# A change to a kernel

A Trainium2 kernel in raw Bass. Each change is traced through the code before it is run; then its result is given, and at the end why.

## The inputs

From the reference program:

~~~python
D_MODEL = 1024
BATCH = 1
SEQ = 512
DEPTH = 1
CTX_LEN = 256
GRID_W = 64
ROPE_THETA = 10000.0
NORM_EPS = 1e-6
Q_BLOCK = 128
A_HEADS = 4
A_HEAD_DIM = 64
A_WIDTH = A_HEADS * 2 * A_HEAD_DIM
B_HEADS = 8
B_NOPE = 64
B_ROPE = 32
B_VDIM = 64
B_Q_RANK = 256
B_KV_RANK = 128
B_WIDTH = B_HEADS * B_VDIM
MIX_WIDTH = A_WIDTH + B_WIDTH
IN_WIDTH = 3 * A_WIDTH + B_Q_RANK + B_KV_RANK + B_ROPE
SPLIT_POINTS = (A_WIDTH, 2 * A_WIDTH, 3 * A_WIDTH, 3 * A_WIDTH + B_Q_RANK,
                3 * A_WIDTH + B_Q_RANK + B_KV_RANK)
FFN_HIDDEN = -(-8 * D_MODEL // (3 * 256)) * 256
DEPTH_2 = 2
HEAD_DIM = 64
A_HEADS_2 = 8
A_KV_HEADS = 2
NB_KH_MAX = 8
NB_KW = 16
C_HEADS = 16
C_KV_HEADS = 2
C_WINDOW = 128
D_FF = 2816
CONV_W = 3
LN_EPS = 1e-5
RMS_EPS = 1e-6
NEG = -1e30
DN_ALPHA = (2 * DEPTH_2) ** 0.25
DN_BETA = (8 * DEPTH_2) ** -0.25
N_EVEN = (DEPTH_2 + 1) // 2
N_ODD = DEPTH_2 // 2
A_Q = A_HEADS_2 * HEAD_DIM
A_KV = A_KV_HEADS * HEAD_DIM
B_W = B_HEADS * HEAD_DIM
def setup_inputs(seed=0):
    out = dict(first_inputs(seed))
    for name, value in second_inputs(seed + 1).items():
        if name != "x":
            out[name + "_2"] = value
    return out
def setup_inputs(seed=0):
    import zlib
    import numpy as np
    out = dict(_drawn_inputs(seed))
    spreads = {}
    factors = {'b_ada': 4.52,
     'q_a_norm': 8.0,
     'kv_a_norm': 8.0,
     'w_q_up': 2.722,
     'diff_lambda': 4.334,
     'diff_subln': 6.333,
     'ctx_2': 5.414,
     'ada_b_2': 5.933,
     'ev_q_gain_2': 8.0,
     'ev_k_gain_2': 8.0,
     'ev_rpb_2': 8.0,
     'od_sink_2': 8.0,
     'ffn_conv_b_2': 8.0}
    for name, (base, spread) in spreads.items():
        noise = np.random.default_rng([zlib.crc32(name.encode()), seed]).standard_normal(out[name].shape)
        drawn = base * np.exp(spread * noise) if base else spread * noise
        out[name] = __import__('jax').numpy.asarray(drawn.astype(out[name].dtype))
    for name, factor in factors.items():
        out[name] = (out[name] * factor).astype(out[name].dtype)
    return out
~~~

## The kernel

This version passes the check below. Parts that the changes do not touch are left out, as marked.

~~~python
import math
from contextlib import ExitStack
import numpy as np
import concourse.bass as bass
from concourse import mybir
F32 = mybir.dt.float32
F32R = mybir.dt.float32r
ALU = mybir.AluOpType
ACT = mybir.ActivationFunctionType
AX = mybir.AxisListType
P = 128
D = 1024
# ... lines 13 to 18 left out
LAT, CTX, ALL = (2, 3, 4, 5), (0, 1), (0, 1, 2, 3, 4, 5)
# ... lines 20 to 42 left out
    def up(self, key=0):
        self.n += self.unit
        self.at[key] = self.n
        return self.sem, self.unit
# ... lines 47 to 51 left out
    def wait_ge(self, sem, value):
        if value > self.had.get(sem.name, 0):
            self.had[sem.name] = value
            self.e.wait_ge(sem, value)
class Count:
    def wait_ge(self, *a, **k):
        return self
# ... lines 59 to 87 left out
class Kit:
# ... lines 89 to 97 left out
        for L in (1, 2):
# ... lines 99 to 113 left out
        self.PS = ctx.enter_context(nc.psum_tensor("PS", [P, 8, 512], F32))
        self.att, self.split_att, self.ff = [], [], []
        for L in range(3):
# ... lines 117 to 147 left out
        self.x_in, self.ring_in, self.ada_in, self.gate_in = sigs("x_in", 6), sigs("ring_in", 6), sigs("ada_in", 2), sigs("gate_in", 4)
# ... lines 149 to 159 left out
        self.pe_proj = sig("pe_proj")
        self.pe_turn = sig("pe_turn")
        self.pe_score = sig("pe_score")
# ... lines 163 to 166 left out
        self.pe_wout = sig("pe_wout")
        self.pe_up = sig("pe_up")
        self.pe_down = sig("pe_down")
        self.pe_end = sig("pe_end")
# ... lines 171 to 187 left out
        self.dv_turned = sig("dv_turned")
        self.dv_bias = sig("dv_bias")
        self.dv_max = sig("dv_max")
        self.dv_p = sig("dv_p")
        self.dv_ptc = sig("dv_ptc")
# ... lines 193 to 195 left out
        self.dv_yg = sig("dv_yg")
# ... lines 197 to 205 left out
        self.dv_wolo = sig("dv_wolo")
        self.dv_xl = sig("dv_xl")
# ... lines 208 to 216 left out
        self.ac_plain = sig("ac_plain")
        self.ac_turned = sig("ac_turned")
        self.ac_exp = sig("ac_exp")
        self.ac_ptc = sig("ac_ptc")
        self.ac_sink = sig("ac_sink")
        self.ac_inv = sig("ac_inv")
        self.ac_out = sig("ac_out")
        self.ac_cat = sig("ac_cat")
# ... lines 225 to 231 left out
        self.ac_xh = sig("ac_xh")
# ... lines 233 to 251 left out
    def x(self, tt):
        return self.X[:, tt * 1024:(tt + 1) * 1024]
# ... lines 254 to 258 left out
    def ring(self, L, slot, a, b):
        m, o = (self.STG, slot) if slot < 2 else (self.att[L]["RB"], slot - 2)
        return m[:, o * 2048:o * 2048 + a * b].rearrange("p (a b) -> p a b", a=a)
# ... lines 262 to 278 left out
    def out_weights(self, L, n, h):
        m, o = (self.split_att[L]["REG"], 2048 + 4096 * h) if n else (self.split_att[L]["RB"], 4096 * h)
        return [m[:, x:x + 2048].rearrange("p (a b) -> p a b", a=4) for x in (o, o + 2048)]
    def residue(self, L, i):
# ... lines 283 to 289 stand in the diff
        return v.rearrange("p (c r) -> p r c", r=8) if (L, vec) == (1, 0) else v
    def turned_from(self, L, vec, c, n):
# ... lines 292 to 340 left out
    def latents(self):
        return (self.LOW[:, 0:1024].rearrange("p (c t) -> p c t", c=2), self.LOW[:, 1024:1792],
                self.LOW[:, 1792:1984].rearrange("p (c t) -> p c t", c=6))
    def reg(self, L, a, b, c=None):
# ... lines 345 to 393 left out
        _, g, h, c0, n = q
# ... lines 395 to 401 left out
        for _, tts in GROUPS[L]:
# ... lines 403 to 453 left out
WOUT_TT = [LAT, LAT + CTX, LAT]
# ... lines 455 to 469 left out
            return i
    return None
# ... lines 472 to 478 stand in the diff
    rest = range(2, len(WOUT_TT[L]))
    return [(0, 0), (1, 0), (0, 1), (1, 1)] + [(i, n) for i in rest for n in range(2)]
def out_place(i):
    return (0, 1, 2, 0, 1, 0)[i]
def out_place_before(i):
    return {3: 0, 4: 1, 5: 3}[i]
def out_made(L):
    n = len(WOUT_TT[L])
    return [[x for x in range(3, n) if out_place_before(x) == i] for i in range(n)]
def out_split(L, p):
    i = p - 11 if L == 0 else p // 2 - 2 if p % 2 == 0 else -1
    return (i // 2, i % 2) if 0 <= i < 4 else None
def ada_steps(p):
    return 2 if p == 0 else 1 if p <= 14 else 0
def turned_ahead(L, vec):
    return (L, vec) in ((1, 1), (2, 0))
def has_turn(L, u):
# ... lines 496 to 498 left out
def sync_program(k, e, w):
# ... lines 500 to 522 left out
    def step(bg, n=1):
        for _ in range(n):
            next(bg, None)
# ... lines 526 to 559 left out
        kind, c0, n, _ = PROJ[0][0]
# ... lines 561 to 569 left out
    for tt in LAT:
# ... lines 571 to 584 left out
    for L in (1, 2):
# ... lines 586 to 599 left out
def tensor_program(k, e, w):
    PS, ident, ones = k.PS, k.ident, k.ones
    rot = {"set": list(range(8)), "n": 0}
    freed = [[] for _ in range(8)]
# ... lines 604 to 611 left out
    def take(key):
        b = claim(key)
        bank_free(b)
        return b
# ... lines 616 to 654 left out
    def step(bg, n=1):
        for _ in range(n):
            next(bg, None)
    def turn_x(L, vec, tts, cs=range(8)):
# ... lines 659 to 691 left out
    def turn(L, u, kind, tt):
        base = scratch(L, u)
        if kind == "b":
            if tt >= 2:
                w.wait_ge(*k.ac_plain((L, u, "cq")))
                b = take(("cq", u))
                for i in range(2):
                    m = e.transpose(PS[:, b, i * P:(i + 1) * P], k.X[:, base + i * P:base + (i + 1) * P], ident)
                m.then_inc(*k.pe_turn.up(("cq", u)))
                freed[b] = [k.dv_turned(("cq", u))]
            w.wait_ge(*k.ac_plain((L, u, "ckv")))
            b = take(("turn", L, u))
            e.transpose(PS[:, b, 0:P], k.X[:, base + 512:base + 640], ident).then_inc(*k.pe_turn.up((L, u)))
            freed[b] = [k.dv_turned((L, u))]
            return
        w.wait_ge(*tile_done(k, L, u, kind, tt))
        b = take(("turn", L, u))
        for i in range(1 if kind == "kva" else 4):
            m = e.transpose(PS[:, b, i * P:(i + 1) * P], k.X[:, base + i * P:base + (i + 1) * P], ident)
        m.then_inc(*k.pe_turn.up((L, u)))
        freed[b] = [k.dv_turned((L, u)) if turned_by_dve(L, u) else k.ac_turned((L, u))]
# ... lines 713 to 728 left out
    def project(L):
# ... lines 730 to 732 left out
        for pi, (kind, c0, n, tts) in enumerate(PROJ[L]):
            parts = [[x.rearrange("p (a b) -> p a b", a=4) for x in k.weights(L, h, n)] for h in range(2)]
            pairs = unit_pairs(L, pi)
            for pair in pairs:
# ... lines 737 to 759 left out
                for h in range(2):
                    wh, wl = parts[h]
# ... lines 762 to 794 left out
    def keys_ready(L):
        us = [u for u, *_ in UNITS[L] if has_turn(L, u)]
        w.wait_ge(*k.ac_turned((L, [u for u in us if not turned_by_dve(L, u) and UNITS[L][u][2] != "b"][-1])))
        w.wait_ge(*k.dv_turned((L, [u for u in us if turned_by_dve(L, u) or UNITS[L][u][2] == "b"][-1])))
# ... lines 799 to 801 left out
            w.wait_ge(*s)
# ... lines 803 to 809 stand in the diff
        def score(self, mm):
            n = self.n
            S = k.scores(self.name, n)
            self.n += 1
            if n >= 2:
                w.wait_ge(*k.ac_exp((self.name, n - 2)))
            for c, width, l, r in mm:
                m = e.matmul(S[:, c:c + width], l, r, start=True, stop=True)
            m.then_inc(*k.pe_score.up((self.name, n)))
        def turn(self, i, at, ready):
            T = PS[:, 4:6, :].rearrange("p b n -> p (b n)")
            Pt = k.att[0]["HT"][:, at * 768:(at + 1) * 768]
# ... lines 822 to 829 stand in the diff
                self.item[("turned", h)] = i
        def out_pair(self, p, n_p, vs):
# ... lines 832 to 834 left out
            for s in freed[b]:
                w.wait_ge(*s)
            for j in range(2):
                w.wait_ge(*k.ac_ptc((self.name, 2 * p + j)))
                w.wait_ge(*k.dv_ptc((self.name, 2 * p + j)))
# ... lines 840 to 843 left out
                                 start=c == 0, stop=c == 5)
# ... lines 845 to 852 stand in the diff
        def __init__(self, name, L, n_p, n_pt):
            self.name, self.n_p, self.n_pt, self.HT = name, n_p, n_pt, k.att[L]["HT"]
        def free(self, b):
            for s in freed[b]:
# ... lines 857 to 872 left out
        def turn(self, i, ready):
            Pt = k.a_place(2 * i)
            w.wait_ge(*ready)
            self.free(6)
            self.free(7)
            for c in range(6):
                for r in range(2):
                    q = slice(64 * r, 64 * r + 64)
                    m = e.transpose(PS[:, 6 + r, 64 * c:64 * c + 64], Pt[q, c * P:(c + 1) * P], ident[q, q])
            m.then_inc(*k.pe_pt.up((self.name, i)))
            freed[6] = [k.ac_ptc((self.name, i))]
            freed[7] = [k.ac_ptc((self.name, i))]
# ... lines 885 to 887 left out
        def out_one(self, i, v):
            pt = self.turned_p(i)
            w.wait_ge(*k.ac_ptc((self.name, i)))
            if i:
                w.wait_ge(*k.ac_out((self.name, i - 1)))
            for c in range(6):
                m = e.matmul(k.result(self.name, i), pt[:, c * P:(c + 1) * P], v(c), start=c == 0, stop=c == 5)
            m.then_inc(*k.pe_out.up((self.name, i)))
            freed[7].append(k.ac_out((self.name, i)))
    def full_mm(l, kt):
        return [(0, 512, l, kt[:, 0:512]), (512, 256, l, kt[:, 512:768])]
    def woven_pairs(L, items):
# ... lines 900 to 903 left out
        def score(p):
            it = items[p]
            big = it["nk"] > 512
            for b in range(it["bank"], it["bank"] + (3 if big else 2)):
                free(b)
            for j, c, n, q, kt in it["mm"]:
                if big and j == 1 and c < it["nk"] - 512:
                    w.wait_ge(*k.pe_side((L, p)))
                m = e.matmul(k.pair_scores(it, j)[:, c:c + n], q, kt, start=True, stop=True)
                if big and j == 0 and c >= 512:
                    m.then_inc(*k.pe_side.up((L, p)))
            m.then_inc(*k.pe_score.up((L, p)))
            if big:
                for b in range(3):
                    freed[b] = [k.ac_exp((L, p, 0)), k.ac_exp((L, p, 1))]
            else:
                for j in range(2):
                    freed[it["bank"] + j] = [k.ac_exp((L, p, j))]
        def turn(p, u):
            unit = turned_units(items[p])[u]
            for r in range(2):
                free(5 + r)
            for i, (j, o) in enumerate(unit):
                w.wait_ge(*k.ac_exp((L, p, j)))
                for r in range(2):
                    q = slice(64 * r, 64 * r + 64)
                    m = e.transpose(PS[:, 5 + r, 64 * i:64 * i + 64], k.p_place(L, p, j)[q, o:o + P], ident[q, q])
            m.then_inc(*k.pe_pt.up((L, p, u)))
            freed[5], freed[6] = [k.ac_ptc((L, p, u))], [k.dv_ptc((L, p, u))]
# ... lines 933 to 953 left out
        for i in range(N + 2):
            if i < N:
                score(i)
            if i >= 2:
                if len(turned_units(items[i - 2])) > 1:
                    turn(i - 2, 1)
                inverse(i - 2)
                result(i - 2)
            if 1 <= i <= N:
                turn(i - 1, 0)
    def pairs(a, items, bg):
        flat = [(p, j) for p in range(len(items)) for j in range(2)]
# ... lines 966 to 1005 stand in the diff
        for c in cs:
            if c < banks:
                b = take(("fx", L, f, c))
            else:
                b = k.bank[("fx", L, f, c)] = k.bank[("fx", L, f, c - banks)]
                for s in freed[b]:
# ... lines 1012 to 1017 left out
    def ffn(L, bg):
# ... lines 1019 to 1066 left out
        def up(pi, gi, wh, wl):
            T = len(groups[gi][1]) * P
            for j in range(2):
                b = take(("up", L, pi, gi, j))
                out = PS[:, b, 0:T] if L == 1 else PS[:, b, :].rearrange("p (f t) -> p f t", f=2)
                for c in range(8):
                    w.wait_ge(*k.dv_wlo((L, pi, c // 4)))
                    m = three(out, wh, wl, j, c, k.fed_group(L, "HH", gi, c), k.fed_group(L, "HL", gi, c))
                m.then_inc(*k.pe_up.up((L, pi, gi, j)))
            up_freed(pi, gi)
        def down(pi, gi, tt, b, c, units, us):
            wh, wl = k.split(L, pi)
# ... lines 1079 to 1091 left out
        for pi, q in enumerate(plan):
            us = chunks[q[1]]
            if q[0] == "up":
                wh, wl = k.split(L, pi)
# ... lines 1096 to 1162 left out
    first_heads = PairAtt("A", 0, 6, 2)
    row_banks = [[take(("row", j, h)) for h in range(2)] for j in range(2)]
    for j in range(2):
        freed[row_banks[j][0]], freed[row_banks[j][1]] = [k.ac_row(j)], [k.dv_row(j)]
# ... lines 1167 to 1178 left out
    rot["set"], rot["n"] = [6, 7], 0
    bg = ada(1, 4)
    step(bg, 8)
# ... lines 1182 to 1197 stand in the diff
        w.wait_ge(*(k.ac_plain(("up", n)) if q else k.dv_bank(("up", n))))
        b = take(("turn", "up", n))
        o = (n % 3) * 640
        for h in range(4):
            m = e.transpose(PS[0:96, b, h * P:(h + 1) * P], k.X[:, o + 96 * h:o + 96 * h + 96], ident)
        m.then_inc(*k.pe_turn.up(("up", n)))
        freed[b] = [k.dv_turned(("up", n)) if n % 2 else k.ac_turned(("up", n))]
    def turn_cat(tt):
        w.wait_ge(*k.dv_sub(("cat", tt)))
        b = take(("cat", tt))
        for i in range(4):
# ... lines 1209 to 1242 stand in the diff
        for hp in range(2):
            for tt in LAT:
# ... lines 1245 to 1252 stand in the diff
    e.drain().then_inc(*k.pe_end.up(("wo", 0)))
    ffn(0, ada(4, 10))
    e.drain().then_inc(*k.pe_end.up(("ff", 0)))
    for L in (1, 2):
        project(L)
        rot["set"], rot["n"] = [6, 7], 0
# ... lines 1259 to 1261 left out
        e.drain().then_inc(*k.pe_end.up(("att", L)))
        bg = ada(10, 16) if L == 1 else ada(16, 17)
        w_out(L, bg if L == 1 else iter(()))
        e.drain().then_inc(*k.pe_end.up(("wo", L)))
# ... lines 1266 to 1305 left out
    _, pi, kind, tt = UNITS[L][u]
# ... lines 1307 to 1346 left out
def layer1_items(k):
# ... lines 1348 to 1364 left out
        if tt in (3, 4):
# ... lines 1366 to 1373 left out
    def context(hp, part):
        mm = []
        for tt in CTX:
# ... lines 1377 to 1398 left out
        for tt in (3, 2, 4, 5):
# ... lines 1400 to 1421 left out
def layer0_items(k):
    out = []
    for g in range(2):
        QB, KB, VB = b_views(k, g)
        for hp in range(2):
            for tt in LAT:
                hs = (2 * hp, 2 * hp + 1)
                mm = []
# ... lines 1430 to 1451 left out
    return (L, pi) in ((0, 26), (1, 7))
# ... lines 1453 to 1461 left out
    return tt in LAT[1:3]
# ... lines 1463 to 1476 left out
def vector_program(k, e, w):
    PS, X = k.PS, k.X
# ... lines 1479 to 1536 left out
    def step(bg, n=1):
        for _ in range(n):
            next(bg, None)
# ... lines 1540 to 1551 left out
    def turn_x(L, vec, cs=range(8)):
# ... lines 1553 to 1618 left out
            e.tensor_scalar(k.latents()[1][:, tt * P:(tt + 1) * P], k.ps(("turn", L, u))[:, 0:P], k.cols("kvn"), None,
                            ALU.mult).then_inc(*k.dv_turned.up((L, u)))
# ... lines 1621 to 1623 left out
            src = k.ps(("turn", L, u))[:, 0:nch * P].rearrange("p (c t) -> p c t", c=nch)
# ... lines 1625 to 1630 left out
        ps, base = k.ps(("proj", L, u)), scratch(L, u) if has_turn(L, u) else 0
# ... lines 1632 to 1680 left out
    def project(L, bg=iter(())):
# ... lines 1682 to 1756 left out
    def mix(i):
# ... lines 1758 to 1763 left out
        e.tensor_scalar(rho, r2, ta, k.NLT[:, 0:1], ALU.mult, ALU.mult).then_inc(*k.dv_rstd.up(("A", i, "rho")))
        w.wait_ge(*k.dv_rstd(("A", i, "rho")))
        e.scalar_tensor_tensor(out=pa, in0=pb, scalar=rho, in1=pa, op0=ALU.mult, op1=ALU.add).then_inc(*k.dv_p.up(("A", i)))
    def pt_tail(name, L, n, nkt, n_p, n_pt):
        if nkt <= 4:
            return
        o = (n_p + n % n_pt) * 768
        w.wait_ge(*k.pe_pt((name, n, 1)))
        if n >= n_pt:
            w.wait_ge(*k.pe_out((name, (n - n_pt) // 2)))
        e.tensor_copy(k.att[L]["HT"][:, o + 512:o + nkt * P], PS[:, k.turned_banks(name) + 1, 0:nkt * P - 512]).then_inc(*k.dv_ptc.up((name, n)))
    def out_weights_low(L, n, h, i):
        hi, lo = k.out_weights(L, n, h)
        x = slice(2 * i, 2 * i + 2)
# ... lines 1778 to 1783 stand in the diff
        for p, it in enumerate(items):
            for j in range(2):
                if n >= 3:
                    pt_tail(name, L, n - 3, items[(n - 3) // 2]["nkt"], 5, 3)
                w.wait_ge(*k.pe_score((name, n)))
# ... lines 1789 to 1791 left out
                n += 1
# ... lines 1793 to 1801 stand in the diff
        def largest_of(p, j):
            it = items[p]
            S, low = k.pair_scores(it, j), k.pair(p, "low", j, it["nq"], 2)
            w.wait_ge(*k.pe_score((L, p)))
            if it["bias"]:
                h, o = it["bias"][j], bias_columns(it["tt"])
                w.wait_ge(*k.nb_in[h % 4](h))
                m = lowest(S, bias_table(k, h)[:, o:o + 512], -NEG, low)
# ... lines 1810 to 1869 left out
    def rms(key, tt, ready, gain=None, src=None):
# ... lines 1871 to 1919 left out
    def split_up(L, pi):
# ... lines 1921 to 1925 left out
        for i, x in enumerate((slice(0, half), slice(half, a * b))):
            w.wait_ge(*k.ac_whi((L, pi, i)))
            e.tensor_tensor(lo[:, x], raw[:, x], hi[:, x].bitcast(F32), ALU.subtract).then_inc(*k.dv_wlo.up((L, pi, i)))
    def w_out(L, bg):
        last = len(WOUT_TT[L]) - 1
        def after(tt):
            if L == 0:
# ... lines 1933 to 1945 stand in the diff
            w.wait_ge(*k.old_in[tt](("wo", L)))
# ... lines 1947 to 1949 left out
            w.wait_ge(*k.old_lg_in[1](("f", 1)))
# ... lines 1951 to 1959 stand in the diff
        if L == 2:
            regain(0)
            regain(1)
        for i, tt in enumerate(WOUT_TT[L]):
            if i == last:
                turn_mid(L, 0)
            if i and (L == 0 or i == last):
                after(WOUT_TT[L][i - 1])
            if i == last:
                split_up(L, 0)
            for n in range(2):
                gi, slot = 0 if tt >= 2 else 2, (2 * i + n) % 4
                y = k.att[L]["REG"][:, 13568 + 512 * slot:14080 + 512 * slot]
                w.wait_ge(*k.pe_wout((L, tt) if n else (L, tt, 0)))
                for s in k.g_made(L, 2, int(tt < 2)):
                    w.wait_ge(*s)
                e.tensor_tensor(y, k.ps(("wo", L, tt, n)), k.G[:, gi * 1024 + n * 512:gi * 1024 + (n + 1) * 512],
                                ALU.mult).then_inc(*k.dv_yg.up(("wo", L, tt, n)))
                if L == 0:
                    w.wait_ge(*k.dv_yg(("wo", L, tt, n)))
                    w.wait_ge(*k.old_in[tt](("wo", L)))
                    old = k.kept(tt)[:, n * 512:(n + 1) * 512]
                    e.tensor_tensor(old, old, y, ALU.add).then_inc(*k.dv_x.up(("wo", L, tt, n)))
                else:
                    w.wait_ge(*k.dv_yg(("wo", L, tt, n)))
                    w.wait_ge(*k.old_in[tt](("wo", L)))
                    w.wait_ge(*k.pe_wout((L, tt)))
# ... lines 1987 to 1989 left out
                    e.scalar_tensor_tensor(out=k.x(tt)[:, n * 512:(n + 1) * 512], in0=old, scalar=ALPHA, in1=y, op0=ALU.mult,
                                           op1=ALU.add).then_inc(*k.dv_x.up(("wo", L, tt, n)))
# ... lines 1992 to 1998 stand in the diff
                regain(i + 2)
            step(bg, (1, 2, 1, 0)[i] if L == 0 else int(i < 4))
        if L == 0:
            after(LAT[-1])
    def ffn(L, bg):
        F, plan, chunks, groups = k.ff[L], PLAN[L], CHUNKS[L], GROUPS[L]
# ... lines 2005 to 2098 left out
                    ps = [k.ps(("up", L, pi, gi, j)) for j in range(2)]
# ... lines 2100 to 2183 left out
    for tt in CTX:
# ... lines 2185 to 2207 left out
    bg = ada(1, 4)
# ... lines 2209 to 2220 left out
    def cat_sum(i):
        w.wait_ge(*k.ac_sq(("cat", i)))
        e.tensor_reduce(ss[:, 4 * i:4 * i + 4], heads(k.att[0]["HT"][:, 512 * i:512 * i + 512], 4), AX.X,
                        ALU.add).then_inc(*k.dv_sum.up(("cat", i)))
    def cat_scaled(i):
        cat = heads(k.x(LAT[i])[:, 0:512], 4)
        w.wait_ge(*k.dv_rstd("cat"))
        e.tensor_tensor(cat, cat, bc_in(sr[:, 4 * i:4 * i + 4], 128), ALU.mult).then_inc(*k.dv_sub.up(("cat", LAT[i])))
    def turned_up(n):
        g, i, _ = up_unit(n)
        QB, KB, VB = b_views(k, g)
        if n % 2 == 0:
            return
        w.wait_ge(*k.pe_turn(("up", n)))
        src = k.ps(("turn", "up", n))[0:96, :].rearrange("p (c t) -> p c t", c=4)
        if i < 4:
# ... lines 2237 to 2250 stand in the diff
        if i < 4:
# ... lines 2252 to 2269 stand in the diff
    step(bg, 100)
    e.drain().then_inc(*k.dv_end.up(("wo", 0)))
    ffn(0, ada(4, 10))
    e.drain().then_inc(*k.dv_end.up(("ff", 0)))
    for L in (1, 2):
# ... lines 2275 to 2277 left out
        w.wait_ge(*k.pe_proj((L, UNITS[L][-1][0])))
        w.wait_ge(*k.row_in())
        w.wait_ge(*k.pe_turn((L, last_turn(L))))
        for tt in ALL if L == 1 else LAT:
# ... lines 2282 to 2284 left out
        bg = ada(10, 16) if L == 1 else ada(16, 17)
# ... lines 2286 to 2289 left out
def scalar_program(k, e, w):
    t, PS, X = k.t, k.PS, k.X
    def copy(dst, src, scale=None):
        if scale is None:
            return e.activation(dst, src, ACT.Copy)
        return e.activation(dst, src, ACT.Copy, scale=scale)
# ... lines 2296 to 2298 left out
    def rms(key, tt, square, ready, src=None):
        for s in ready:
            w.wait_ge(*s)
        e.activation(square, k.x(tt) if src is None else src, ACT.Square, accum_out=k.small("rms", tt, 0)).then_inc(*k.ac_sq.up(key))
# ... lines 2303 to 2313 left out
        e.activation(k.turned_in(L, vec, c, n), k.turned_from(L, vec, c, n), ACT.Identity, bias=sh[:, c:c + 1],
                     scale=sc[:, c:c + 1]).then_inc(*k.ac_ht.up((L, vec, c)))
# ... lines 2316 to 2320 left out
    def turn_x(L, vec, cs=range(8)):
# ... lines 2322 to 2335 left out
        hi, _ = k.weights(L, h, n)
# ... lines 2337 to 2347 left out
        copy(dst, k.ps(("turn", L, u))[:, 0:nch * P].rearrange("p (c t) -> p c t", c=nch), scale).then_inc(*k.ac_turned.up((L, u)))
# ... lines 2349 to 2356 left out
        ps, base = k.ps(("proj", L, u)), scratch(L, u) if has_turn(L, u) else 0
# ... lines 2358 to 2451 left out
    def power(name, L, n, nk, at, sign=1.0):
        w.wait_ge(*k.dv_max((name, n | 1 if name == "A" else n)))
        dst = k.a_place(n) if name == "A" else k.att[L]["HT"][:, at * 768:at * 768 + nk]
        e.activation(dst, k.scores(name, n)[:, 0:nk], ACT.Exp, bias=k.small("att", n),
                     scale=sign, accum_out=k.small("att", n, 1)).then_inc(*k.ac_exp.up((name, n)))
    def out_weights_high(L, n, h, i):
# ... lines 2458 to 2466 stand in the diff
            o = (5 + n % 3) * 768
            w.wait_ge(*k.pe_pt(("B", n, 0)))
            if n >= 3:
                w.wait_ge(*k.pe_out(("B", (n - 3) // 2)))
            copy(k.att[0]["HT"][:, o:o + 512], PS[:, 4, 0:512]).then_inc(*k.ac_ptc.up(("B", n)))
        def result(p):
            it = items[p]
            w.wait_ge(*k.pe_out(("B", p)))
            copy(k.x(it["tt"])[:, it["col"] * P:(it["col"] + 1) * P], k.result("B", p)).then_inc(*k.ac_out.up(("B", p)))
        for p, it in enumerate(items):
            for j in range(2):
                n = 2 * p + j
                if n >= 3:
                    pt_head(n - 3)
                if n >= 5:
                    w.wait_ge(*k.pe_pt(("B", n - 5, 1)))
                power("B", 0, n, it["nk"], n % 5)
            if n >= 5:
# ... lines 2485 to 2493 stand in the diff
        items = items_of(k, L)
        N = len(items)
        def turned_p(p, u):
# ... lines 2497 to 2502 left out
            copy(*half_turned(k, L, p, it, u, 0)).then_inc(*k.ac_ptc.up((L, p, u)))
# ... lines 2504 to 2538 left out
    def turn_mid(L, f):
# ... lines 2540 to 2547 left out
        def high(c):
            w.wait_ge(*(k.dv_y(("fx", L, f, c)) if c % 2 else k.ac_y(("fx", L, f, c))))
            copy(k.fed(L, "HH", f, c), k.fed_work(L, f, c)).then_inc(*k.ac_hi.up(("fx", L, f, c)))
# ... lines 2551 to 2565 left out
    def split_up(L, pi):
# ... lines 2567 to 2569 left out
        hi, _ = k.split_place(L, pi, a * b)
# ... lines 2571 to 2573 left out
        else:
            w.wait_ge(*(k.pe_wout((L, WOUT_TT[L][-1], 0)) if pi < 2 else k.split_done(L, pi - 2)))
        w.wait_ge(*k.ring_in[pi % 2](("ff", L, pi)))
        for i, x in enumerate((slice(0, half), slice(half, a * b))):
            if gated(L, pi):
                w.wait_ge(*k.dv_wg((pi, i)))
            copy(hi[:, x], raw[:, x]).then_inc(*k.ac_whi.up((L, pi, i)))
    def w_out(L):
        last = len(WOUT_TT[L]) - 1
        def norm(tt):
            if L == 0:
                o = 1024
# ... lines 2586 to 2609 stand in the diff
                norm(WOUT_TT[L][i - 1])
            if i == last:
# ... lines 2612 to 2649 left out
                        ps = k.ps(("up", L, pi, gi, j))[:, 0:T]
# ... lines 2651 to 2687 left out
    for tt in CTX:
# ... lines 2689 to 2693 left out
    for tt in CTX:
# ... lines 2695 to 2732 left out
    for i, tt in enumerate(LAT):
        w.wait_ge(*k.ac_out(("A", 12 + i)))
        e.activation(k.att[0]["HT"][:, 512 * i:512 * i + 512], k.x(tt)[:, 0:512], ACT.Square).then_inc(*k.ac_sq.up(("cat", i)))
    def turned_up(n):
        g, i, _ = up_unit(n)
        QB, KB, VB = b_views(k, g)
        if n % 2:
            return
        w.wait_ge(*k.pe_turn(("up", n)))
        src = k.ps(("turn", "up", n))[0:96, :].rearrange("p (c t) -> p c t", c=4)
        if i < 4:
            copy(QB[:, :, i * P:(i + 1) * P], src, S_B).then_inc(*k.ac_turned.up(("up", n)))
        else:
            copy(KB[:, :, (i - 4) * P:(i - 3) * P], src).then_inc(*k.ac_turned.up(("up", n)))
    w.wait_ge(*k.pe_end("A"))
    for n in range(20):
        g, i, tt = up_unit(n)
# ... lines 2750 to 2772 stand in the diff
    e.drain().then_inc(*k.ac_end.up(("wo", 0)))
    ffn(0)
    e.drain().then_inc(*k.ac_end.up(("ff", 0)))
    for L in (1, 2):
        w.wait_ge(*k.block_multiplied(L - 1))
        project(L)
        w.wait_ge(*k.pe_proj((L, UNITS[L][-1][0])))
        w.wait_ge(*k.pe_turn((L, last_turn(L))))
        for tt in ALL if L == 1 else LAT:
# ... lines 2782 to 2788 left out
def gpsimd_program(k, e, w):
# ... lines 2790 to 2806 left out
    def step(bg, n=1):
        for _ in range(n):
            next(bg, None)
# ... lines 2810 to 2828 left out
    def project(L, blocks=iter(())):
# ... lines 2830 to 2885 left out
        for i, tt in enumerate(WOUT_TT[L]):
# ... lines 2887 to 2898 left out
        for tt in LAT:
# ... lines 2900 to 2962 left out
    blocks = row_blocks(1, 4)
# ... lines 2964 to 2969 left out
    w.wait_ge(*k.ac_plain((0, 7)))
    w.wait_ge(*k.pe_pt(("A", 0)))
    for n in range(20):
        o, i = n % 3 * 640, up_unit(n)[1]
# ... lines 2974 to 2978 left out
        else:
            if n >= 3:
                w.wait_ge(*k.pe_turn(("up", n - 3)))
            e.tensor_copy(ov[:, :, 64:96], bc_mid(KR[:, i - 4, :], 4)).then_inc(*k.pl_kr.up(("up", n)))
    step(blocks, 12)
    e.drain().then_inc(*k.pl_end.up(("att", 0)))
    w_out(0, blocks)
    e.drain().then_inc(*k.pl_end.up(("wo", 0)))
    ffn(0)
    e.drain().then_inc(*k.pl_end.up(("ff", 0)))
    for L in (1, 2):
        w.wait_ge(*k.block_multiplied(L - 1))
        for tt in ALL if L == 1 else LAT:
# ... lines 2992 to 2996 left out
        w.wait_ge(*k.pe_proj((L, UNITS[L][-1][0])))
# ... lines 2998 to 3012 left out
        items = items_of(k, L)
# ... lines 3014 to 3139 left out
~~~

## The check

Each version is built for the chip and then run in the instruction-level simulator with its race detector on. The run must end, and the outputs must be finite and agree with the reference within bounds. A version can fail by a data race, a semaphore race, a deadlock, NaN or inf, wrong values, a read of memory that it has not written, or a refusal by the build. The simulator fills memory that was never written with NaN and refuses most reads of bytes that still belong to an earlier tile.

## Change 1, to the kernel above

~~~diff
--- before.py
+++ after.py
@@ -283,7 +283,7 @@
         return self.att[L]["HT"][:, i * 1024:(i + 1) * 1024]
     def out_parts(self, L, i):
         tt = WOUT_TT[L][i]
-        o = (10240, 11264, 0)[out_place(i)]
+        o = ((0, 10240, 11264) if L == 0 else (10240, 11264, 0))[out_place(i)]
         return self.split_att[L]["REG"][:, o:o + 1024], self.XL[:, tt * 1024:(tt + 1) * 1024]
     def turned_in(self, L, vec, c, n):
         v = self.turn_place(L, vec, c, n)
@@ -472,7 +472,7 @@
 def up_unit(n):
     g, i = n // 10, (n + 4) % 10
     return g, i, LAT[i] if i < 4 else ALL[i - 4]
-CAT_TURNED = 6
+CAT_TURNED = 10
 def turned_by_dve(L, u):
     return u % 2 == 1
 def out_order(L):
@@ -803,7 +803,7 @@
     class Att:
         def __init__(self, name, n_pt):
             self.name, self.n_pt, self.n, self.outs = name, n_pt, 0, 0
-            for b in range(6):
+            for b in range(4):
                 for s in freed[b]:
                     w.wait_ge(*s)
             self.item = {}
@@ -822,8 +822,8 @@
             for h, a in enumerate((0, 4)):
                 w.wait_ge(*ready)
                 prior = self.item.get(("turned", h))
-                if prior is not None:
-                    w.wait_ge(*(k.dv_ptc((self.name, prior)) if h else k.ac_ptc((self.name, prior))))
+                for s in freed[4 + h] if prior is None else [(k.dv_ptc if h else k.ac_ptc)((self.name, prior))]:
+                    w.wait_ge(*s)
                 for c in range(a, min(6, a + 4)):
                     m = e.transpose(T[:, c * P:(c + 1) * P], Pt[:, c * P:(c + 1) * P], ident)
                 m.then_inc(*k.pe_pt.up((self.name, i, h)))
@@ -845,8 +845,6 @@
             m.then_inc(*k.pe_out.up((self.name, p)))
             freed[b] = [k.ac_out((self.name, p))]
         def close(self):
-            for b in range(4):
-                freed[b] = [k.ac_exp((self.name, self.n - 1))]
             freed[4] = [k.ac_ptc((self.name, self.item[("turned", 0)]))]
             freed[5] = [k.dv_ptc((self.name, self.item[("turned", 1)]))]
     class PairAtt:
@@ -966,40 +964,53 @@
         def late_turn(n):
             a.turn(n, n % 5, k.dv_p((a.name, n)))
         for n, (p, j) in enumerate(flat):
+            if n == 16:
+                w.wait_ge(*k.ac_turned(("up", 18)))
+                w.wait_ge(*k.dv_turned(("up", 19)))
+                w.wait_ge(*k.ac_plain(("up", 19)))
             if n >= 3:
                 late_turn(n - 3)
-            a.score(items[p]["mm"][j])
+            if n >= 2:
+                a.score(items[p]["mm"][j])
             if j == 1:
                 if n >= 5:
                     a.out_pair(p - 2, 5, items[p - 2]["v"])
                 step(bg, ada_steps(p))
         n = len(flat)
         late_turn(n - 3)
+        for b in range(4):
+            freed[b] = [k.ac_exp((a.name, n - 2 + b // 2))]
+        rot["set"], rot["n"] = list(range(8)), 0
+        out_product(0, 0, 0)
+        late_turn(n - 2)
         a.out_pair(len(items) - 2, 5, items[-2]["v"])
-        late_turn(n - 2)
         late_turn(n - 1)
+        out_product(0, 1, 0)
         a.out_pair(len(items) - 1, 5, items[-1]["v"])
         a.close()
+    def out_product(L, i, n):
+        tt = WOUT_TT[L][i]
+        xh, xl = k.out_parts(L, i)
+        b = take(("wo", L, tt, n))
+        for c in range(8):
+            wh, wl = k.out_weights(L, n, c // 4)
+            x = slice(c * P, (c + 1) * P)
+            w.wait_ge(*k.ac_xh((L, tt, c // 4)))
+            w.wait_ge(*k.dv_wolo((L, n, c // 4, c % 4 // 2)))
+            e.matmul(PS[:, b, :], xh[:, x], wh[:, c % 4, :], start=c == 0, stop=False)
+            e.matmul(PS[:, b, :], xh[:, x], wl[:, c % 4, :], start=False, stop=False)
+            w.wait_ge(*k.dv_xl((L, tt, c // 4)))
+            m = e.matmul(PS[:, b, :], xl[:, x], wh[:, c % 4, :], start=False, stop=c == 7)
+        m.then_inc(*k.pe_wout.up((L, tt) if n else (L, tt, 0)))
+        freed[b] = [k.dv_yg(("wo", L, tt, n))]
     def w_out(L, bg):
         for x in (k.dv_end, k.ac_end, k.pl_end):
             w.wait_ge(*x(("att", L)))
-        for i, n in out_order(L):
+        for i, n in out_order(L)[2 if L == 0 else 0:]:
             tt = WOUT_TT[L][i]
-            xh, xl = k.out_parts(L, i)
-            b = take(("wo", L, tt, n))
-            for c in range(8):
-                wh, wl = k.out_weights(L, n, c // 4)
-                x = slice(c * P, (c + 1) * P)
-                w.wait_ge(*k.ac_xh((L, tt, c // 4)))
-                w.wait_ge(*k.dv_wolo((L, n, c // 4, c % 4 // 2)))
-                e.matmul(PS[:, b, :], xh[:, x], wh[:, c % 4, :], start=c == 0, stop=False)
-                e.matmul(PS[:, b, :], xh[:, x], wl[:, c % 4, :], start=False, stop=False)
-                w.wait_ge(*k.dv_xl((L, tt, c // 4)))
-                m = e.matmul(PS[:, b, :], xl[:, x], wh[:, c % 4, :], start=False, stop=c == 7)
-            m.then_inc(*k.pe_wout.up((L, tt) if n else (L, tt, 0)))
-            freed[b] = [k.dv_yg(("wo", L, tt, n))]
+            out_product(L, i, n)
+            step(bg, {(2, 0): 3, (2, 1): 2, (3, 1): 2}.get((i, n), 0) if L == 0 else n * (3, 1, 1, 1, 0, 0)[i])
             if n:
-                step(bg, ((3, 2, 2, 0) if L == 0 else (3, 1, 1, 1, 0, 0))[i])
                 if i == len(WOUT_TT[L]) - 2:
                     turn_mid(L, 0, range(8), 8)
     def turn_mid(L, f, cs, banks):
@@ -1182,16 +1193,34 @@
     V = k.reg(0, 5120, 8192, 6)
     def values_of(i):
         return lambda c: V[:, c, i // 4 * P:(i // 4 + 1) * P]
-    for i in range(2, 18):
+    CQT, CKVT, _ = k.latents()
+    def up_product(n):
+        g, i, tt = up_unit(n)
+        wq, wkv = k.ring(0, 2 + 2 * g, 2, 384), k.ring(0, 3 + 2 * g, 1, 512)
+        if i < 4:
+            w.wait_ge(*k.ring_in[2 + 2 * g](("qup", g)))
+            b = take(("proj", "up", n))
+            for c in range(2):
+                m = e.matmul(PS[:, b, 0:384], CQT[:, c, (tt - 2) * P:(tt - 1) * P], wq[:, c, :], start=c == 0, stop=c == 1)
+            m.then_inc(*k.pe_proj.up(("qup", g, tt)))
+        else:
+            w.wait_ge(*k.ring_in[3 + 2 * g](("kvup", g)))
+            b = take(("proj", "up", n))
+            e.matmul(PS[:, b, :], CKVT[:, tt * P:(tt + 1) * P], wkv[:, 0, :], start=True,
+                     stop=True).then_inc(*k.pe_proj.up(("kvup", g, tt)))
+        freed[b] = [k.ac_plain(("up", n))]
+    w.wait_ge(*k.dv_turned((0, 11)))
+    rot["set"], rot["n"] = list(range(5)), 0
+    for i in range(2, 19):
         if i < 16:
             first_heads.scores(i)
-        first_heads.turn(i - 2, k.dv_p(("A", i - 2)))
+        for n in {16: (0, 1), 17: (2, 3), 18: (4,)}.get(i, ()):
+            up_product(n)
+        if i < 18:
+            first_heads.turn(i - 2, k.dv_p(("A", i - 2)))
         if i >= 3:
             first_heads.out_one(i - 3, values_of(i - 3))
-    first_heads.out_one(15, values_of(15))
     e.drain().then_inc(*k.pe_end.up("A"))
-    rot["set"], rot["n"] = list(range(8)), 0
-    CQT, CKVT, _ = k.latents()
     def turn_up(n):
         q = up_unit(n)[1] < 4
         w.wait_ge(*(k.pl_rope(("up", n)) if q else k.pl_kr(("up", n))))
@@ -1209,34 +1238,16 @@
             m = e.transpose(PS[:, b, i * P:(i + 1) * P], k.x(tt)[:, i * P:(i + 1) * P], ident)
         m.then_inc(*k.pe_turn.up(("cat", tt)))
         freed[b] = [k.ac_cat(tt)]
-    w.wait_ge(*k.dv_turned((0, 11)))
-    for n in range(20):
-        g, i, tt = up_unit(n)
-        wq, wkv = k.ring(0, 2 + 2 * g, 2, 384), k.ring(0, 3 + 2 * g, 1, 512)
-        if i < 4:
-            w.wait_ge(*k.ring_in[2 + 2 * g](("qup", g)))
-            b = take(("proj", "up", n))
-            for c in range(2):
-                m = e.matmul(PS[:, b, 0:384], CQT[:, c, (tt - 2) * P:(tt - 1) * P], wq[:, c, :], start=c == 0, stop=c == 1)
-            m.then_inc(*k.pe_proj.up(("qup", g, tt)))
-        else:
-            w.wait_ge(*k.ring_in[3 + 2 * g](("kvup", g)))
-            b = take(("proj", "up", n))
-            e.matmul(PS[:, b, :], CKVT[:, tt * P:(tt + 1) * P], wkv[:, 0, :], start=True,
-                     stop=True).then_inc(*k.pe_proj.up(("kvup", g, tt)))
-        freed[b] = [k.ac_plain(("up", n))]
-        if n % 10:
-            turn_up(n - 1)
+    rot["set"], rot["n"] = [5, 6, 7, 0, 1, 2, 3, 4], 0
+    for n in range(5, 20):
+        if n == 17:
+            rot["set"], rot["n"] = [4, 5, 6, 7], 0
+        up_product(n)
+        for x in {5: (0, 1), 6: (2, 3)}.get(n, (n - 3,)):
+            turn_up(x)
         if n == CAT_TURNED:
             for x in LAT:
                 turn_cat(x)
-        if n % 10 == 9:
-            turn_up(n)
-    rot["set"], rot["n"] = [6, 7], 0
-    w.wait_ge(*k.ac_turned(("up", 18)))
-    w.wait_ge(*k.dv_turned(("up", 19)))
-    w.wait_ge(*k.ac_plain(("up", 19)))
-    a = Att("B", 3)
     items = []
     for g in range(2):
         QB, KB, VB = b_views(k, g)
@@ -1245,8 +1256,17 @@
                 hs = (2 * hp, 2 * hp + 1)
                 items.append({"mm": [full_mm(QB[:, h, (tt - 2) * P:(tt - 1) * P], KB[:, h, :]) for h in hs], "nkt": 6,
                               "v": [lambda i, h=h, VB=VB: VB[:, i, h * 64:(h + 1) * 64] for h in hs]})
+    w.wait_ge(*k.ac_turned(("up", 8)))
+    w.wait_ge(*k.dv_turned(("up", 9)))
+    w.wait_ge(*k.ac_plain(("up", 9)))
+    a = Att("B", 3)
+    a.score(items[0]["mm"][0])
+    turn_up(17)
+    a.score(items[0]["mm"][1])
+    turn_up(18)
+    turn_up(19)
+    rot["set"], rot["n"] = [6, 7], 0
     pairs(a, items, bg)
-    rot["set"], rot["n"] = list(range(8)), 0
     e.drain().then_inc(*k.pe_end.up(("att", 0)))
     w_out(0, bg)
     step(bg, 100)
@@ -1778,6 +1798,13 @@
         w.wait_ge(*k.ac_wohi((L, n, h, i)))
         e.tensor_tensor(lo[:, x, :], k.ring(L, h, 4, 512)[:, x, :], hi[:, x, :].bitcast(F32),
                         ALU.subtract).then_inc(*k.dv_wolo.up((L, n, h, i)))
+    def out_low(L, i):
+        xh, xl = k.out_parts(L, i)
+        tt = WOUT_TT[L][i]
+        for h in range(2):
+            x = slice(h * 512, h * 512 + 512)
+            w.wait_ge(*k.ac_xh((L, tt, h)))
+            e.tensor_tensor(xl[:, x], k.x(tt)[:, x], xh[:, x].bitcast(F32), ALU.subtract).then_inc(*k.dv_xl.up((L, tt, h)))
     def pairs(name, L, bg):
         items = items_of(k, L)
         n = 0
@@ -1793,9 +1820,16 @@
             step(bg, ada_steps(p))
             if out_split(0, p - 1):
                 out_weights_low(0, 0, *out_split(0, p - 1))
+        out_low(0, 0)
         normal(name, L, n - 1, items[-1]["nk"], 5)
-        for i in (n - 3, n - 2, n - 1):
-            pt_tail(name, L, i, items[i // 2]["nkt"], 5, 3)
+        pt_tail(name, L, n - 3, 6, 5, 3)
+        out_low(0, 1)
+        out_weights_low(0, 1, 0, 0)
+        out_weights_low(0, 1, 0, 1)
+        pt_tail(name, L, n - 2, 6, 5, 3)
+        out_weights_low(0, 1, 1, 0)
+        out_weights_low(0, 1, 1, 1)
+        pt_tail(name, L, n - 1, 6, 5, 3)
     def woven_pairs(L):
         items = items_of(k, L)
         N = len(items)
@@ -1933,13 +1967,6 @@
                 rms(("mid", tt), tt, [k.dv_x(("wo", 0, tt, n)) for n in range(2)], src=k.kept(tt))
             else:
                 layer_norm("a", L, tt, [k.dv_x(("wo", L, tt, 1))])
-        def low(i):
-            xh, xl = k.out_parts(L, i)
-            tt = WOUT_TT[L][i]
-            for h in range(2):
-                x = slice(h * 512, h * 512 + 512)
-                w.wait_ge(*k.ac_xh((L, tt, h)))
-                e.tensor_tensor(xl[:, x], k.x(tt)[:, x], xh[:, x].bitcast(F32), ALU.subtract).then_inc(*k.dv_xl.up((L, tt, h)))
         def regain(i):
             tt, gain = LAT[i], k.ln_gain("f", 1)
             old = k.residue(L, i)
@@ -1951,9 +1978,9 @@
             e.tensor_tensor(old, old, gain[:, 1024:2048], ALU.add).then_inc(*k.dv_old.up(i))
         for s in k.ends(("att", L)):
             w.wait_ge(*s)
-        for i in range(3):
-            low(i)
-        for h in range(2):
+        for i in range(2 if L == 0 else 0, 3):
+            out_low(L, i)
+        for h in range(2 if L else 0):
             for i in range(2):
                 out_weights_low(L, 1, h, i)
         step(bg, 2 if L else 3)
@@ -1992,7 +2019,7 @@
                 if L == 1 and i == last:
                     mid_low(1, 0, 6 + n)
             for x in out_made(L)[i]:
-                low(x)
+                out_low(L, x)
             if L and i != last - 1:
                 after(tt)
             if L == 2 and i + 2 <= last:
@@ -2237,14 +2264,11 @@
             e.tensor_scalar(QB[:, :, i * P:(i + 1) * P], src, S_B, None, ALU.mult).then_inc(*k.dv_turned.up(("up", n)))
         else:
             e.tensor_copy(KB[:, :, (i - 4) * P:(i - 3) * P], src).then_inc(*k.dv_turned.up(("up", n)))
-    w.wait_ge(*k.pe_end("A"))
     for n in range(20):
         g, i, tt = up_unit(n)
         o = n % 3 * 640
         ps = heads(k.ps(("proj", "up", n))[:, 0:384 if i < 4 else 512], 4)
         ov = heads(X[:, o:o + 384], 4)
-        if n % 10:
-            turned_up(n - 1)
         if n >= 3:
             w.wait_ge(*k.pe_turn(("up", n - 3)))
         w.wait_ge(*k.pe_proj(("qup" if i < 4 else "kvup", g, tt)))
@@ -2252,18 +2276,20 @@
             rope(("up", n), ps[:, :, 64:96], 4, "cosb", "sinb", 32, tt, X[:, o + 384:o + 512], X[:, o + 512:o + 640])
         else:
             e.tensor_copy(ov[:, :, 0:64], ps[:, :, 0:64]).then_inc(*k.dv_bank.up(("up", n)))
-        if n % 10 == 9:
-            turned_up(n)
-        if n < 2:
-            cat_sum(2 * n)
-            cat_sum(2 * n + 1)
-        if n == 1:
+        if n >= 3:
+            turned_up(n - 3)
+        if 2 <= n < 4:
+            cat_sum(2 * n - 4)
+            cat_sum(2 * n - 3)
+        if n == 3:
             w.wait_ge(*k.dv_sum(("cat", 3)))
             variance("cat", ss, sa, 1.0 / 128, 1e-6)
-        if n == 2:
+        if n == 5:
             root_inverse("cat", sa, sr)
-        if 2 <= n < 6:
-            cat_scaled(n - 2)
+        if 5 <= n < 9:
+            cat_scaled(n - 5)
+    turned_up(17)
+    turned_up(19)
     pairs("B", 0, bg)
     e.drain().then_inc(*k.dv_end.up(("att", 0)))
     w_out(0, bg)
@@ -2458,9 +2484,21 @@
         hi, _ = k.out_weights(L, n, h)
         x = slice(2 * i, 2 * i + 2)
         if L == 0:
-            w.wait_ge(*k.pe_proj(("qup", 1, 5)))
+            w.wait_ge(*(k.pe_score(("B", 31)) if n else k.pe_proj(("qup", 1, 5))))
         w.wait_ge(*k.ring_in[h](("wo", L, n)))
         copy(hi[:, x, :], k.ring(L, h, 4, 512)[:, x, :]).then_inc(*k.ac_wohi.up((L, n, h, i)))
+    def out_high(L, i):
+        xh, _ = k.out_parts(L, i)
+        tt = WOUT_TT[L][i]
+        if L == 0 and i < 2:
+            w.wait_ge(*k.pe_score(("B", 31)))
+            w.wait_ge(*k.ac_cat(tt))
+            w.wait_ge(*k.ac_out(("B", 12 + i)))
+        if i >= 3:
+            w.wait_ge(*k.pe_wout((L, WOUT_TT[L][out_place_before(i)])))
+        for h in range(2):
+            x = slice(h * 512, h * 512 + 512)
+            copy(xh[:, x], k.x(tt)[:, x]).then_inc(*k.ac_xh.up((L, tt, h)))
     def pairs():
         items = items_of(k, 0)
         def pt_head(n):
@@ -2485,9 +2523,14 @@
                 result(p - 2)
             if out_split(0, p):
                 out_weights_high(0, 0, *out_split(0, p))
+        out_high(0, 0)
         pt_head(n - 2)
+        out_high(0, 1)
+        for h in range(2):
+            for i in range(2):
+                out_weights_high(0, 1, h, i)
+        pt_head(n - 1)
         result(p - 1)
-        pt_head(n - 1)
         pt_head(n)
         result(p)
     def woven_pairs(L):
@@ -2586,24 +2629,16 @@
                 rms(("mid", tt), tt, k.reg(0, o, o + 1024), [k.dv_x(("wo", 0, tt, n)) for n in range(2)], k.kept(tt))
             else:
                 layer_norm("a", L, tt)
-        def high(i):
-            xh, _ = k.out_parts(L, i)
-            tt = WOUT_TT[L][i]
-            if i >= 3:
-                w.wait_ge(*k.pe_wout((L, WOUT_TT[L][out_place_before(i)])))
-            for h in range(2):
-                x = slice(h * 512, h * 512 + 512)
-                copy(xh[:, x], k.x(tt)[:, x]).then_inc(*k.ac_xh.up((L, tt, h)))
         for s in k.ends(("att", L)):
             w.wait_ge(*s)
-        for i in range(3):
-            high(i)
-        for h in range(2):
+        for i in range(2 if L == 0 else 0, 3):
+            out_high(L, i)
+        for h in range(2 if L else 0):
             for i in range(2):
                 out_weights_high(L, 1, h, i)
         for i, tt in enumerate(WOUT_TT[L]):
             for x in out_made(L)[i]:
-                high(x)
+                out_high(L, x)
             if i == last:
                 turn_mid(L, 0)
             if i and (L == 0 or i == last):
@@ -2750,23 +2785,22 @@
         _, _, VB = b_views(k, g)
         o = n % 3 * 640
         ps = heads(k.ps(("proj", "up", n))[:, 0:384 if i < 4 else 512], 4)
-        if n % 10:
-            turned_up(n - 1)
         if i < 4:
             w.wait_ge(*k.dv_rope(("up", n)))
             copy(heads(X[:, o:o + 384], 4)[:, :, 0:64], ps[:, :, 0:64]).then_inc(*k.ac_plain.up(("up", n)))
         else:
             w.wait_ge(*k.dv_bank(("up", n)))
             copy(heads(VB[:, tt, :], 4), ps[:, :, 64:128]).then_inc(*k.ac_plain.up(("up", n)))
-        if n % 10 == 9:
-            turned_up(n)
-        if n == 1:
+        if n >= 3:
+            turned_up(n - 3)
+        if n == 4:
             root("cat", k.small("sub", 0, 16, 16))
         if n == CAT_TURNED:
             for x in LAT:
                 w.wait_ge(*k.pe_turn(("cat", x)))
                 w.wait_ge(*k.dv_lam("sub"))
                 copy(k.x(x)[:, 0:512], k.ps(("cat", x)), k.NLT[:, 1:2]).then_inc(*k.ac_cat.up(x))
+    turned_up(18)
     pairs()
     e.drain().then_inc(*k.ac_end.up(("att", 0)))
     w_out(0)
~~~

### Trace

1. The diff, in order.
 - `out_parts`: at L == 0 the places become REG 0, 10240, 11264.
 - `CAT_TURNED`: 6 to 10.
 - `Att.__init__` waits on banks 0-3 only. `Att.turn` waits on `freed[4 + h]` at its first turn. `close` no longer writes `freed[0..3]`.
 - PE `pairs`: g=1 waits at n == 16, scores 0 and 1 issued by the caller, two `out_product` calls in the tail.
 - PE `w_out`: skips two products and moves the ada steps.
 - PE A loop: products `up` 0-4 in banks 0-4. Then the 5..19 loop with new rotations, scores B 0 and 1, and turns 17-19.
 - Vector: `out_low` and low weights moved into the B tail. `pe_end("A")` wait removed, turns lag by three, cat work later.
 - Scalar: `out_high` with new waits, tail reordered, turns lag by three, `root` at n == 4.

2. A loop count. Before, turns 0-15 came at i = 2..17, outs 0-14 at i = 3..17, and out 15 afterwards. Now i = 18 skips the turn, makes `up_product(4)` and `out_one(15)`. Outs are 0-15, so nothing is lost.

3. Banks 0-4 for products 0-4: does a product overwrite an unread A score? `take` calls `bank_free(b)`, which waits for `freed[b]`. The score lines that set it are left out, but `free` in the same class and the take path use the same list. Scores 14 and 15 are issued before product 0, so their release entries would already stand there.

4. Vector without `pe_end("A")`. It writes X[o..] with o = 0, 640, 1280 (X 0:1920) after `pe_proj` of the product. PE matmuls complete in program order, so `pe_proj(kvup,0,tt)` lies after `pe_pt(A,0)`, which is what gpsimd waits on before writing the same columns. KB and QB writes wait for `pe_turn(up, n)`, issued after the `drain` that follows `out_one(15)`. Scalar keeps `w.wait_ge(*k.pe_end("A"))` before VB writes. The A values cannot be overwritten early.

5. Rotation from n = 5, set [5,6,7,0,1,2,3,4]: product 5 in bank 5, turns 0, 1 in 6, 7; product 6 in 0, turns 2, 3 in 1, 2; product 7 in 3, turn 4 in 4. Product 6 needs `ac_plain(up,0)`. Turn 3 needs vector n = 3, which waits `pe_turn(up,0)`, issued at PE n = 5. No cycle.
 Middle: product 10 in bank 1, turn 7 in 2, cats in 3, 4, 5, 6. These follow product 7, turn 4, product 8 and turn 5, all released by vector and scalar at n <= 8.
 Last: product 17 in 4, turn 14 in 5; 18 in 6, 15 in 7; 19 in 4, 16 in 5.

6. Cat order. Vector sums at n = 2, 3, variance at 3; scalar `root` at 4; vector inverse at 5, scaled at 5-8. PE `turn_cat` at n = 10 waits `dv_sub`; scalar reads it at its n = 10. Each producer precedes its consumer without needing PE n = 11.

7. Turns on readers: vector turns n-3 for odd numbers up to 15 (at n = 18), then 17 and 19. Scalar turns even numbers up to 16 (at n = 19), then 18. All of 0-19 are covered once.

8. Early scores B 0, 1. They read g=0, with waits `ac_turned(up,8)`, `dv_turned(up,9)`, `ac_plain(up,9)`. PE turn 9 is at n = 12, so they are met. Att waits `freed[0..3]`. Turn 17 takes bank 6, 18 bank 7, 19 bank 4; banks 0-3 hold scores. The first B turn waits `freed[4]` (turn 19) and `freed[5]` (turn 16). Item 8 (flat n = 16) is the first with g=1 and has its three waits. `if n >= 2` avoids double scoring.

9. B tail on PE: turn 29, `freed[0,1]` = exp 30, `freed[2,3]` = exp 31, product (0,0) in bank 0. B score 31 has the other parity, so its bank is not touched. Turn 30 needs ptc 29; scalar `pt_head(29)` follows `out_high(0,0)`, which needs score 31 and `ac_out(B,12)`, made at p = 14. `ac_out(B,13)` is made at p = 15. Vector: `out_low(0,0)`, normal 31, tail 29. Turn 31 needs ptc 30, behind the n=1 weight splits, which need `ring_in[h](("wo",0,1))`. The sync lines that issue that load are left out. No printed line closes a cycle.

10. Data under the new writes. `out_high(0,0)` writes REG 0:1024 and weights n=1 write REG 2048:10240, both after `pe_score(B,31)`, the last reader of QB and KB. Out pairs 14 and 15 still read VB; the layout in `b_views` is left out. XL 2048:4096 is written while PT slots at HT 3840:6144 live; whether XL shares bytes with HT is not printed. Results 14 and 15 write x of tiles 4 and 5, not tiles 2 and 3 being split.

11. `w_out(0)` list: `[2:]` gives (0,1), (1,1), (2,0), (2,1), (3,0), (3,1). Vector and scalar make `range(2, 3)` only, and weights n=1 are not repeated. Place 0 is reused by product 3 behind `pe_wout(LAT[0])`. ada steps total 7 on PE and 3 + 1 + 2 + 1 = 7 on vector.

12. Does the moved ada order lock banks? Products hold 0, 1, 2, 3, 4 if `out_pair` does not rotate. Three steps at one bank each would take 5, 6, 7, and (2,1) takes 0 after `dv_yg` of (0,0). A fourth step that took bank 1 would wait for `dv_yg` of (1,0), which vector makes after its own fourth step. That would be a cycle, if the generator still has steps and takes a bank at that step. The generator's body is left out: 8 steps precede A and 16 run in pairs, so three row parts of eight steps would be exhausted by then. The printed lines do not establish the cycle.

13. Weighing. The printed ordering closes everywhere it can be followed. The riskiest new access is the early split into REG and XL. For QB and KB, REG is closed by `w.wait_ge(*k.pe_score(("B", 31)))`; the VB layout, XL and the ada banks of step 12 stay open on unseen lines. The forecast is a pass, with a deadlock in layer 0's `w_out` as the main alternative.

Verdict before the run: it passes the check (chance of passing: 62 in 100).

### Result

The version deadlocked.

~~~text
DeadlockException: Deadlock detected!
simulate(): machine quiescent with 10 timeline(s) still parked — deadlock:
  Core 0: PE waits for ACT, ACT waits for DVE, DVE waits for PE.
  Core 0: PE is stuck at I-12535 (EventSemaphore, just before kernel.py:1000): ac_y (Sem231) is 0 and must be >= 1. ACT I-2459 (Activation, kernel.py:2603) would add 1, but ACT is stuck at it; 177 more instructions would add to it.
  Core 0: ACT is stuck at I-2459 (Activation, kernel.py:2603): dv_mod (Sem181) is 5 and must be >= 6. DVE I-6040 (TensorScalarPtr, kernel.py:1542) would add 1, but DVE is stuck at it; 14 more instructions would add to it.
  Core 0: DVE is stuck at I-6040 (TensorScalarPtr, kernel.py:1542): pe_ada (Sem160) is 3 and must be >= 4. PE I-12590 (Matmult, kernel.py:651) would add 1, but comes 50 instructions after I-12535, where PE is stuck; 28 more instructions would add to it.
  Core 0: PL is stuck at I-689 (EventSemaphore, just before kernel.py:2931): dv_x (Sem201) is 6 and must be >= 7. DVE I-6085 (TensorTensor, kernel.py:2009) would add 1, but comes 24 instructions after I-6040, where DVE is stuck; 61 more instructions would add to it.
  Core 0: SP is stuck at I-107 (DMACopy, kernel.
~~~

## Trying a fix

Step 12 weighed the ada steps only against banks; the fault is their place. PE waits for `ac_y` 1, from `turn_mid`; ACT there waits for `dv_mod` 6; DVE waits for `pe_ada` 4. The `dv_x` count of 6 likely puts DVE at its seventh step, after tile i == 2. PE made five of seven steps: the change put two at `(3, 1)`, behind `turn_mid` and both last products, whose 48 matmuls fit the 50 instructions. A repair has to put all seven before `turn_mid`, as before the change.

~~~diff
--- before.py
+++ after.py
@@ -1010,5 +1010,5 @@
             tt = WOUT_TT[L][i]
             out_product(L, i, n)
-            step(bg, {(2, 0): 3, (2, 1): 2, (3, 1): 2}.get((i, n), 0) if L == 0 else n * (3, 1, 1, 1, 0, 0)[i])
+            step(bg, {(2, 0): 3, (2, 1): 4}.get((i, n), 0) if L == 0 else n * (3, 1, 1, 1, 0, 0)[i])
             if n:
                 if i == len(WOUT_TT[L]) - 2:
~~~

PE now makes 3 + 4 = 7 steps before `turn_mid`, matching the seven that DVE makes before the last tile, so `pe_ada`, `dv_mod` and `ac_y` can follow in turn. The failed run likely shows DVE past every `dv_yg` of the first three tiles with only five PE steps, so the two moved steps should find banks. The main risk is a hidden race: product 3 now keeps REG 0:1024 while left-out feed-forward lines begin to write. Chance of passing: 77 in 100.

The patched version passed the check.

The run confirms that seven PE steps before `turn_mid` end the deadlock and that the feared race on REG 0:1024 does not appear; the version was not run on a chip. The patch cures the fault. It gives up only placing two steps behind (3,1). "A repair has to put all seven before `turn_mid`" is not shown: six were never tried. The try rests in part on left-out lines, those of the ada steps and of the feed-forward; what it says of DVE's place and of the banks is marked likely.

## Why change 1 failed

Rule, from the printed wait chain: banks that `turn_mid` fills can be reused only after its results are modulated, so the ada work behind that modulation must stand before the reuse in PE's queue.

What protected these lines was the old tuple `(3, 2, 2, 0)[i]`: its 3 + 2 + 2 steps all ran before `turn_mid(L, 0, range(8), 8)`, which takes eight banks. A chip would hang as well: matmuls start and complete in program order, and an unsatisfiable semaphore wait is a hang by the Trainium skill's page on debugging hangs.

The trace in hindsight. The check in step 11 was too weak: "ada steps total 7 on PE and 3 + 1 + 2 + 1 = 7 on vector" compares totals, not positions. It never placed the steps against `turn_mid(L, 0, range(8), 8)`, a context line of the same hunk. Listing the order before ((2,1), last 2 steps, `turn_mid`, (3,0)) and after ((2,1), 2 steps, `turn_mid`, (3,0), (3,1), 2 steps) shows the last two moved behind a call that fills all eight banks.

Step 12 asked about bank locks but stopped at (2,1), with a cycle through `dv_yg` of (1,0). The run got past that point, and the patched version, which keeps the three steps at (2,0), passed. Its escape, that "three row parts of eight steps would be exhausted by then", was a guess about a left-out body; the message shows ada work still owed in `w_out`. Step 13's "closes everywhere it can be followed" was therefore too strong. It did name a deadlock in layer 0's `w_out` as the alternative, though through another cycle.

To carry over. When background steps are redistributed in an in-order queue, compare their running count before and after at each point where a PSUM bank is reused whose release depends on those steps, not only the total. A call that takes all the banks makes the next product such a point when their release depends on those steps. Follow what must be produced before those banks are released.
